# A change to a kernel

A Trainium2 kernel in Tile. Each change is traced through the code before it is run; then its result is given, and at the end why.

## The inputs

From the reference program:

~~~python
D_MODEL = 1024
BATCH = 1
SEQ = 512
DEPTH = 2
N_MIXERS = 2
N_Q_HEADS = 8
N_KV_HEADS = 2
HEAD_DIM = D_MODEL // N_Q_HEADS
Q_PER_KV = N_Q_HEADS // N_KV_HEADS
ROT_DIM = HEAD_DIM // 4
ROPE_THETA = 500000.0
WINDOW = 128
BLOCK = 128
D_RNN = 3 * D_MODEL // 2
N_RNN_BLOCKS = 16
RNN_BLOCK_W = D_RNN // N_RNN_BLOCKS
CONV_W = 4
CONV_LEFT = 2
LRU_C = 8.0
D_FF = 4 * D_MODEL
DN_ALPHA = (2.0 * DEPTH) ** 0.25
DN_BETA = (8.0 * DEPTH) ** -0.25
LN_EPS = 1e-5
ADA_INIT = 0.5
N_ATTN_LAYERS = (DEPTH + N_MIXERS - 1) // N_MIXERS
N_RNN_LAYERS = DEPTH // N_MIXERS
kernel_name = "hybrid_swa_rglru_adaln_deepnorm_encoder"
_drawn_inputs = setup_inputs
def setup_inputs(seed: int = 0) -> dict:
    key = jax.random.key(seed)
    ks = jax.random.split(key, 24)
    nrm = lambda k, shape, s: jax.random.normal(k, shape, jnp.float32) * s
    u = jax.random.uniform(ks[17], (N_RNN_LAYERS, 2, D_RNN), jnp.float32, 0.9, 0.999)
    s_lam = u ** (1.0 / LRU_C)
    lam = jnp.log(s_lam) - jnp.log1p(-s_lam)
    return {
        "x": nrm(ks[0], (BATCH, SEQ, D_MODEL), 1.0),
        "c": nrm(ks[1], (BATCH, D_MODEL), 1.0),
        "ada_w": nrm(ks[2], (DEPTH, 2, D_MODEL, 3 * D_MODEL), ADA_INIT * D_MODEL ** -0.5),
        "ada_b": nrm(ks[3], (DEPTH, 2, 3 * D_MODEL), 0.01),
        "ln_g": 1.0 + nrm(ks[4], (DEPTH, 2, D_MODEL), 0.02),
        "ln_b": nrm(ks[5], (DEPTH, 2, D_MODEL), 0.02),
        "attn_w_in": nrm(ks[6], (N_ATTN_LAYERS, D_MODEL, (N_Q_HEADS + 2 * N_KV_HEADS) * HEAD_DIM), D_MODEL ** -0.5),
        "attn_w_out": nrm(ks[7], (N_ATTN_LAYERS, N_Q_HEADS * HEAD_DIM, D_MODEL), DN_BETA * (N_Q_HEADS * HEAD_DIM) ** -0.5),
        "attn_sinks": nrm(ks[8], (N_ATTN_LAYERS, N_Q_HEADS), 1.0),
        "rnn_w_in": nrm(ks[9], (N_RNN_LAYERS, D_MODEL, 2 * D_RNN), D_MODEL ** -0.5),
        "rnn_conv_w": nrm(ks[10], (N_RNN_LAYERS, CONV_W, D_RNN), CONV_W ** -0.5),
        "rnn_conv_b": nrm(ks[11], (N_RNN_LAYERS, D_RNN), 0.01),
        "rnn_w_a": nrm(ks[12], (N_RNN_LAYERS, 2, N_RNN_BLOCKS, RNN_BLOCK_W, RNN_BLOCK_W), RNN_BLOCK_W ** -0.5),
        "rnn_b_a": nrm(ks[13], (N_RNN_LAYERS, 2, D_RNN), 0.01),
        "rnn_w_x": nrm(ks[14], (N_RNN_LAYERS, 2, N_RNN_BLOCKS, RNN_BLOCK_W, RNN_BLOCK_W), RNN_BLOCK_W ** -0.5),
        "rnn_b_x": nrm(ks[15], (N_RNN_LAYERS, 2, D_RNN), 0.01),
        "rnn_lam": lam,
        "rnn_w_out": nrm(ks[16], (N_RNN_LAYERS, D_RNN, D_MODEL), DN_BETA * D_RNN ** -0.5),
        "mlp_w1": nrm(ks[18], (DEPTH, D_MODEL, D_FF), D_MODEL ** -0.5),
        "mlp_w2": nrm(ks[19], (DEPTH, D_FF, D_MODEL), DN_BETA * D_FF ** -0.5),
    }
def setup_inputs(seed=0):
    import zlib
    import numpy as np
    out = dict(_drawn_inputs(seed))
    spreads = {}
    factors = {'attn_sinks': 8.0, 'rnn_conv_b': 3.113, 'rnn_b_a': 64.0, 'rnn_b_x': 30.086}
    for name, (base, spread) in spreads.items():
        noise = np.random.default_rng([zlib.crc32(name.encode()), seed]).standard_normal(out[name].shape)
        drawn = base * np.exp(spread * noise) if base else spread * noise
        out[name] = __import__('jax').numpy.asarray(drawn.astype(out[name].dtype))
    for name, factor in factors.items():
        out[name] = (out[name] * factor).astype(out[name].dtype)
    return out
~~~

## The kernel

This version passes the check below. Parts that the changes do not touch are left out, as marked.

~~~python
import math
from contextlib import ExitStack
import numpy as np
import concourse.bass as bass
import concourse.tile as tile
from concourse import mybir
F32 = mybir.dt.float32
F32R = mybir.dt.float32r
AF = mybir.ActivationFunctionType
ALU = mybir.AluOpType
D = 1024
S = 512
KT = 8
TB = 4
NH = 8
D_RNN = 1536
D_FF = 4096
BW = 96
ALPHA = 4.0 ** 0.25
EPS = 1e-5
QSCALE = 128 ** -0.5
THETA = 500000.0
N_WQ = 8
N_ATTN = N_WQ + 2 + 3 + 8
N_MLP = 64
U_ATTN = 0
U_MLP0 = U_ATTN + N_ATTN
U_RNN = U_MLP0 + N_MLP
N_RNN = 24 + 8 + 12
U_MLP1 = U_RNN + N_RNN
N_UNITS = U_MLP1 + N_MLP
def rnn_perm():
    perm = []
    for g in range(4):
        for j in range(3):
            b = 4 * g + j
            perm += list(range(b * BW, b * BW + BW))
            lo = (4 * g + 3) * BW + 32 * j
            perm += list(range(lo, lo + 32))
    return np.array(perm)
# ... lines 41 to 56 left out
def pack(inp):
# ... lines 58 to 72 left out
    W = np.zeros((N_UNITS, 128, 1024), x.dtype)
# ... lines 74 to 82 left out
    def mtile(w, m):
        return w.reshape(-1, 128, w.shape[1])[:, :, m * 128 : (m + 1) * 128].transpose(1, 0, 2).reshape(128, -1)
    def kpair(w, k, fh):
        return (
            w[k * 128 : (k + 2) * 128, fh * 512 : (fh + 1) * 512].reshape(2, 128, 512).transpose(1, 0, 2).reshape(128, 1024)
        )
# ... lines 89 to 105 left out
    ga, gx = f["rnn_w_a"][0], f["rnn_w_x"][0]
    for i, s in enumerate(rnn_schedule()):
        u = U_RNN + i
        if s[0] == "xr":
            W[u] = mtile(wx, 3 * s[1] + s[2])
        elif s[0] == "gate":
            W[u] = mtile(wg, 3 * s[1] + s[2])
        elif s[0] == "g":
            g, d = s[1], s[2]
            for kind, w in ((0, ga), (1, gx)):
                for j in range(4):
                    o = (kind * 4 + j) * BW
                    W[u, :BW, o : o + BW] = w[d, 4 * g + j]
        else:
            _, c, fh, kp = s
            W[u] = kpair(wo, c * 6 + 2 * kp, fh)
    out["W"] = W
    cols = [f["rnn_conv_w"][0][j][perm].reshape(12, 128).T for j in range(4)]
    cols.append(f["rnn_conv_b"][0][perm].reshape(12, 128).T)
    cols += [f["rnn_lam"][0][d][perm].reshape(12, 128).T for d in range(2)]
    out["rcols"] = np.ascontiguousarray(np.stack(cols, 1))
    gb = np.zeros((128, 4, 16), x.dtype)
    for d in range(2):
        gb[:BW, 2 * d] = f["rnn_b_a"][0][d].reshape(16, BW).T
        gb[:BW, 2 * d + 1] = f["rnn_b_x"][0][d].reshape(16, BW).T
    out["gb"] = gb
    out["sinks"] = np.ascontiguousarray(np.broadcast_to(f["attn_sinks"][0], (128, NH)))
    inv = (THETA ** (-np.arange(0, 32, 2, dtype=np.float64) / 32)).astype(np.float32)
    ang = (np.arange(S, dtype=np.float32)[:, None] * inv[None]).astype(np.float64)
    cs, sn = np.cos(ang).T, np.sin(ang).T
    out["rope"] = np.stack([np.concatenate([cs, cs]), np.concatenate([-sn, sn])], 1).astype(np.float32)
    q, kk = np.arange(128)[:, None], np.arange(384)[None]
    out["mask"] = np.where((kk >= q) & (kk <= q + 256), 0.0, -1e30).astype(np.float32)
    out["ident"] = np.eye(128, dtype=np.float32)
    return out
class Kernel:
    def __init__(self, nc, tc, I, O, ctx):
        self.nc, self.tc, self.I, self.O = nc, tc, I, O
        self.sb = ctx.enter_context(tc.tile_pool(name="sb", bufs=1))
        self.sm = ctx.enter_context(tc.tile_pool(name="sm", bufs=3))
        self.pp = ctx.enter_context(tc.tile_pool(name="pp", bufs=8, space=bass.MemoryType.PSUM))
        self.dr = ctx.enter_context(tc.tile_pool(name="dr", bufs=1, space=bass.MemoryType.DRAM))
        t = self.region
        self.NW, self.NR = 6, 4
        self.w = [t(f"w{i}", 2048) for i in range(self.NW)]
        self.raw = [t(f"raw{i}", 1024) for i in range(self.NR)]
        self.ht = t("ht", 8192)
        self.hid = [t(f"hid{i}", 512) for i in range(16)]
        self.xb = [t(f"xb{i}", 1024) for i in range(TB)]
        self.rows = [t(f"row{i}", 1024) for i in range(5)]
        self.ex = [t(f"ex{i}", 512) for i in range(17)]
        self.ident = t("ident", 128)
        self.free_w = list(range(self.NW))
        self.free_r = list(range(self.NR))
        self.unit_slot, self.unit_raw = {}, {}
        self.next_dma = self.next_conv = 0
        self.limit = N_UNITS
        self.bgq = []
        self.n_conv = 0
        self.modes = ["AV"]
        self.banned = None
    def region(self, name, n):
        return self.sb.tile([128, n], F32, tag=name, name=name)
    def renew(self, kind, idx):
        n = {"hid": 512, "xb": 1024, "ex": 512, "w": 2048}[kind]
        for i in idx:
            getattr(self, kind)[i] = self.region(f"{kind}{i}", n)
    def small(self, tag, n=4):
        return self.sm.tile([128, n], F32, tag=tag, name=tag)
    def ps(self):
        return self.pp.tile([128, 512], F32, tag="ps", name="ps")
    def unit_cols(self, u):
        if u < N_WQ and u % 2 == 1:
            return 128, 768
        if U_RNN <= u < U_MLP1 and self.rseq[u - U_RNN][0] == "g":
            return BW, 768
        return 128, 1024
    def dma_unit(self):
        u = self.next_dma
        if u >= self.limit or not self.free_r:
            return False
        r = self.free_r.pop(0)
        self.unit_raw[u] = r
        p, n = self.unit_cols(u)
        self.nc.sync.dma_start(out=self.raw[r][:p, :n], in_=self.I["W"][u, :p, :n])
        self.next_dma += 1
        return True
    def conv_unit(self):
        u = self.next_conv
        if u >= self.next_dma or not self.free_w:
            return False
        r = self.unit_raw[u]
        s = self.free_w.pop(0)
        self.unit_slot[u] = s
        p, n = self.unit_cols(u)
        src = self.raw[r][:p, :n]
        hi = self.w[s][:p, :n].bitcast(F32R)
        lo = self.w[s][:p, 1024 : 1024 + n].bitcast(F32R)
        mode = self.modes[self.n_conv % len(self.modes)]
        if mode[0] == "A":
            self.nc.scalar.copy(out=hi, in_=src)
        elif mode[0] == "V":
            self.nc.vector.tensor_copy(out=hi, in_=src)
        else:
            self.nc.gpsimd.tensor_scalar(out=hi, in0=src, scalar1=1.0, scalar2=None, op0=ALU.mult)
        eng = self.nc.vector if mode[1] == "V" else self.nc.gpsimd
        eng.tensor_tensor(out=lo, in0=src, in1=hi.bitcast(F32), op=ALU.subtract)
        self.free_r.append(r)
        self.next_conv += 1
        self.n_conv += 1
        return True
    def prep(self, last, ahead=2):
        while self.next_conv <= min(last + ahead, self.limit - 1):
            while self.next_dma <= self.next_conv:
                assert self.dma_unit()
            if not self.conv_unit():
                break
        assert self.next_conv > last or last >= self.limit
        while self.next_dma < self.limit and self.next_dma <= last + ahead + self.NR and len(self.free_r) > self.keep_raw:
            self.dma_unit()
    keep_raw = 0
    def done(self, u):
        s = self.unit_slot.pop(u)
        if s != self.banned:
            self.free_w.append(s)
    def W(self, u, a, b, p=128):
        t = self.w[self.unit_slot[u]]
        return t[:p, a:b].bitcast(F32R), t[:p, 1024 + a : 1024 + b].bitcast(F32R)
    def mm3(self, out, l, r, start, stop):
        mm = self.nc.tensor.matmul
        (lh, ll), (rh, rl) = l, r
        mm(out, lhsT=lh, rhs=rh, start=start, stop=False, skip_group_check=True)
        mm(out, lhsT=lh, rhs=rl, start=False, stop=False, skip_group_check=True)
        mm(out, lhsT=ll, rhs=rh, start=False, stop=stop, skip_group_check=True)
    def split(self, src, hi, lo, f32=None):
        self.nc.scalar.copy(out=hi, in_=src)
        self.nc.vector.tensor_tensor(out=lo, in0=src, in1=hi.bitcast(F32), op=ALU.subtract)
    def HT(self, k, lo=0, hi=512):
        a = k * 512
        return self.ht[:, a + lo : a + hi].bitcast(F32R), self.ht[:, 4096 + a + lo : 4096 + a + hi].bitcast(F32R)
    def HID(self, k, lo=0, hi=512):
        return self.hid[2 * k][:, lo:hi].bitcast(F32R), self.hid[2 * k + 1][:, lo:hi].bitcast(F32R)
    def bg(self, n=1):
        for _ in range(n):
            if self.bgq:
                self.bgq.pop(0)()
    def flush_bg(self):
        while self.bgq:
            self.bg()
    def gemv_tasks(self, idx, part, acc, dst, sink_row=None, red=None):
        nc = self.nc
        state = {}
        def load(k):
            def f():
                if k < KT:
                    assert self.free_r
                    r = self.free_r.pop(0)
                    state[k] = r
                    nc.sync.dma_start(
                        out=self.raw[r][:, :], in_=self.I["adaw"][idx, k * 128 : (k + 1) * 128, part * D : (part + 1) * D]
                    )
                if k == 0:
                    nc.gpsimd.memset(acc, 0.0)
                    nc.sync.dma_start(out=acc[0:1, :], in_=self.I["adab"][idx : idx + 1, part * D : (part + 1) * D])
                if k > 0:
                    r = state.pop(k - 1)
                    nc.vector.scalar_tensor_tensor(
                        out=acc, in0=self.raw[r][:, :], scalar=self.sc[:, k - 1 : k], in1=acc, op0=ALU.mult, op1=ALU.add
                    )
                    self.free_r.append(r)
            return f
        def reduce():
            for h in range(2):
                c = slice(h * 512, h * 512 + 512)
                t = dst[:, c] if dst is not None else red[h][:, :]
                nc.gpsimd.partition_all_reduce(t, acc[:, c], 128, bass.bass_isa.ReduceOp.add)
                if sink_row is not None:
                    nc.sync.dma_start(out=self.mods[sink_row : sink_row + 1, c], in_=t[0:1, :])
        return [load(k) for k in range(KT + 1)] + [reduce]
    def load_ln_rows(self, i):
        nc = self.nc
        nc.sync.dma_start(out=self.rows[1][:, :], in_=self.I["lng"][i].partition_broadcast(128))
        nc.sync.dma_start(out=self.rows[2][:, :], in_=self.I["lnb"][i].partition_broadcast(128))
    def mod_rows(self, tmp):
        v = self.nc.vector
        r = self.rows
        v.scalar_tensor_tensor(out=tmp, in0=r[3][:, :], scalar=1.0, in1=r[2][:, :], op0=ALU.add, op1=ALU.mult)
        v.tensor_tensor(out=r[4][:, :], in0=r[4][:, :], in1=tmp, op=ALU.add)
        v.scalar_tensor_tensor(out=r[3][:, :], in0=r[3][:, :], scalar=1.0, in1=r[1][:, :], op0=ALU.add, op1=ALU.mult)
    def evac(self, t, fh, psum, first, final):
        nc = self.nc
        c0 = fh * 512
        xs = self.xb[t][:, c0 : c0 + 512]
        tmp = self.ex[14 + (t & 1)][:, :] if final else self.ex[1 + 2 * (t & 1)][:, :]
        nc.vector.scalar_tensor_tensor(
            out=tmp, in0=self.rows[0][:, c0 : c0 + 512], scalar=1.0, in1=psum[:, :], op0=ALU.add, op1=ALU.mult
        )
        if first:
            nc.vector.scalar_tensor_tensor(out=xs, in0=xs, scalar=ALPHA, in1=tmp, op0=ALU.mult, op1=ALU.add)
        elif final:
            nc.vector.tensor_tensor(out=xs, in0=xs, in1=tmp, op=ALU.add)
        else:
            nc.gpsimd.tensor_tensor(out=xs, in0=xs, in1=tmp, op=ALU.add)
        if final:
            if fh == 0:
                self.st[t] = self.small(f"st{t}", 12)
            nc.vector.bn_stats(out=self.st[t][:, fh * 6 : fh * 6 + 6], in_=xs)
    def ln_block(self, t, last=False):
        nc = self.nc
        v = nc.vector
        xs = self.xb[t][:, :]
        mv = self.small("mv", 8)
        v.bn_aggr(out=mv[:, 0:2], in_=self.st[t][:, :].rearrange("p (a b) -> p a b", a=2))
        nc.scalar.activation(out=mv[:, 2:3], in_=mv[:, 1:2], func=AF.Sqrt, bias=self.eps[:, 0:1])
        v.tensor_scalar(out=mv[:, 3:4], in0=mv[:, 1:2], scalar1=EPS, scalar2=None, op0=ALU.add)
        v.reciprocal(out=mv[:, 4:5], in_=mv[:, 2:3])
        v.scalar_tensor_tensor(out=mv[:, 5:6], in0=mv[:, 4:5], scalar=mv[:, 3:4], in1=mv[:, 4:5], op0=ALU.mult, op1=ALU.mult)
        v.tensor_scalar(out=mv[:, 5:6], in0=mv[:, 5:6], scalar1=-0.5, scalar2=1.5, op0=ALU.mult, op1=ALU.add)
        v.tensor_tensor(out=mv[:, 6:7], in0=mv[:, 4:5], in1=mv[:, 5:6], op=ALU.mult)
        mu, rstd = mv[:, 0:1], mv[:, 6:7]
        for fh in range(2):
# ... lines 327 to 329 left out
            h = self.ex[4 * (t & 1) + 2 * fh][:, :]
            g, b = (self.rows[1], self.rows[2]) if last else (self.rows[3], self.rows[4])
            v.scalar_tensor_tensor(out=u, in0=xh, scalar=mu, in1=g[:, c], op0=ALU.subtract, op1=ALU.mult)
            v.scalar_tensor_tensor(out=h, in0=u, scalar=rstd, in1=b[:, c], op0=ALU.mult, op1=ALU.add)
            if last:
                nc.sync.dma_start(out=self.O[t * 128 : t * 128 + 128, c], in_=h)
                continue
            pt = self.ps()
# ... lines 338 to 349 left out
    def warm_sqrt(self):
        s = self.small("warm", 1)
        self.nc.scalar.activation(out=s, in_=self.eps[:, 0:1], func=AF.Sqrt)
    def m_tiles(self, units, sink, nsplit):
        i = 0
        while i < len(units):
# ... lines 356 to 359 left out
            for half in range(2 if n > 1 else 1):
                lo, hi = (half * 256, half * 256 + 256) if n > 1 else (0, 512)
                for u, p in zip(grp, tiles):
                    for k in range(KT):
                        self.mm3(p[:, lo:hi], self.W(u, k * 128, k * 128 + 128), self.HT(k, lo, hi), k == 0, k == KT - 1)
                    if half == 1 or n == 1:
                        sink(u, p)
                        self.done(u)
# ... lines 368 to 370 left out
    def out_tiles(self, u0, npair, act, sink, t_outer):
        us = [u0 + i for i in range(npair)]
        if not t_outer:
            tiles = [self.ps() for _ in range(TB)]
            for kp in range(npair):
                u = us[kp]
# ... lines 377 to 392 left out
        for t in range(TB):
            p = self.ps()
            for kp in range(npair):
                self.prep(us[kp], ahead=max(0, min(2, us[0] + self.NW - 1 - us[kp])))
                for i in range(2):
                    k = 2 * kp + i
                    self.mm3(
                        p[:, :], act(k, t * 128, t * 128 + 128), self.W(us[kp], i * 512, i * 512 + 512), k == 0, k == 2 * npair - 1
                    )
                if t == TB - 1:
                    self.done(us[kp])
            sink(t, p)
    def setup(self):
        nc, I = self.nc, self.I
        t = self.region
        self.rseq = rnn_schedule()
        self.sc = t("sc", 8)
        self.eps = t("eps", 1)
        self.ones = t("ones", 1)
        self.ab0 = t("ab0", 16)
        self.sinks = t("sinks", 8)
        self.rc = t("rc", 84)
        self.gb = t("gb", 64)
        self.s8 = t("s8", 48)
        self.st = {}
        self.mods = self.dr.tile([4, 1024], F32, tag="mods", name="mods")
        cT, sg = self.small("cT", 8), self.small("sg", 8)
        nc.sync.dma_start(out=cT, in_=I["cT"])
        nc.sync.dma_start(out=self.ab0[:, :], in_=I["ab0"].rearrange("p a b -> p (a b)"))
        nc.gpsimd.memset(self.eps, EPS)
        nc.gpsimd.memset(self.ones, 1.0)
        nc.scalar.activation(out=sg, in_=cT, func=AF.Sigmoid)
        nc.vector.tensor_tensor(out=self.sc[:, :], in0=cT, in1=sg, op=ALU.mult)
    def late_consts(self):
        nc, I = self.nc, self.I
        nc.sync.dma_start(out=self.ident[:, :], in_=I["ident"])
        nc.sync.dma_start(out=self.sinks[:, :], in_=I["sinks"])
    def rope_split(self, psum, hi, lo, tmp, sw):
        nc = self.nc
        nc.scalar.copy(out=tmp, in_=psum)
        r = tmp[0:32]
        nc.vector.stream_shuffle(out=sw[0:32], in_=r, mask=[(i + 16) % 32 for i in range(32)])
        e = nc.gpsimd
        e.tensor_tensor(out=sw[0:32], in0=sw[0:32], in1=self.sin, op=ALU.mult)
        e.tensor_tensor(out=r, in0=r, in1=self.cos, op=ALU.mult)
        e.tensor_tensor(out=r, in0=r, in1=sw[0:32], op=ALU.add)
        nc.scalar.copy(out=hi, in_=tmp)
        nc.vector.tensor_tensor(out=lo, in0=tmp, in1=hi.bitcast(F32), op=ALU.subtract)
    def attn(self):
        nc, I = self.nc, self.I
        v = nc.vector
        hid = self.hid
        def OT(h, lo=0, hi=512):
            if h < 4:
                return self.HID(h, lo, hi)
            a = (h - 4) * 1024
            return self.ht[:, a + lo : a + hi].bitcast(F32R), self.ht[:, a + 512 + lo : a + 512 + hi].bitcast(F32R)
        def KTt(kv, lo, hi):
            return self.HID(4 + kv, lo, hi)
        def V(t, lo, hi):
            return hid[12 + t][:, lo:hi].bitcast(F32R), hid[12 + t][:, 256 + lo : 256 + hi].bitcast(F32R)
        def Q(h, lo, hi):
            a = self.ex[2 * (h % 5)], self.ex[2 * (h % 5) + 1]
            return a[0][:, lo:hi].bitcast(F32R), a[1][:, lo:hi].bitcast(F32R)
        qf = [self.ex[10], self.ex[11]]
        sw = [self.rows[4][:, 0:512], self.rows[4][:, 512:1024]]
        self.cos, self.sin = self.rows[3][0:32, 0:512], self.rows[3][0:32, 512:1024]
        mask = self.ex[12][:, 0:384]
        acc0 = [self.rows[0][:, 0:512], self.rows[0][:, 512:1024]]
        cols = self.region("cols", 16)
        def ada_chunk(j):
            acc = acc0[j % 2]
            for kk in range(4):
                r = self.free_r.pop(0)
                nc.sync.dma_start(out=self.raw[r][:, :], in_=I["ada0"][4 * j + kk])
                for i in range(2):
                    k = 2 * kk + i
                    src = self.raw[r][:, i * 512 : i * 512 + 512]
                    if k == 0:
                        v.tensor_scalar(out=acc, in0=src, scalar1=self.sc[:, 0:1], scalar2=None, op0=ALU.mult)
                    else:
                        v.scalar_tensor_tensor(out=acc, in0=src, scalar=self.sc[:, k : k + 1], in1=acc, op0=ALU.mult, op1=ALU.add)
                self.free_r.append(r)
        def mod_cols(j):
            acc = acc0[j % 2]
# ... lines 478 to 495 left out
        tiles = []
# ... lines 497 to 540 left out
        def PT(j, n):
            t, hi, lo = pt_at[j]
            return self.xb[t][:, hi : hi + n].bitcast(F32R), self.xb[t][:, lo : lo + n].bitcast(F32R)
        n_s = [0]
        srings = [self.xb[3][:, 0:384], self.xb[3][:, 512:896], self.ex[13][:, 0:384], self.ex[14][:, 0:384]]
        def sring():
            n_s[0] += 1
            return srings[n_s[0] % 4]
# ... lines 549 to 574 left out
            def transposes(b, s, j0):
                for i in range(s.shape[1] // 128):
                    j = j0 + i
                    if j not in pj:
                        pj[j] = self.ps()
                    o = b * 128 - q_lo[j]
                    nc.tensor.transpose(pj[j][:, o : o + 128], s[:, i * 128 : i * 128 + 128], self.ident[:, :])
            def put(j):
                hi, lo = PT(j, pt_n[j])
                self.split(pj[j][:, : pt_n[j]], hi, lo)
# ... lines 585 to 597 left out
        for h in range(3):
# ... lines 599 to 606 left out
            self.bg(3)
        self.bgq += self.gemv_tasks(1, 1, accv, self.rows[3]) + self.gemv_tasks(1, 0, accv, self.rows[4])
        self.load_ln_rows(0)
        for h in range(3, 8):
# ... lines 611 to 613 left out
        for t in range(TB):
            nc.sync.dma_start(out=self.xb[t][:, :], in_=I["x"][:, t, :])
        self.renew("ex", range(10))
        self.flush_bg()
        self.mod_rows(accv)
        self.keep_raw = 0
        self.warm_sqrt()
        self.out_tiles(uo, 4, OT, lambda t, p: self.evac(t, 0, p, True, False) or self.stats(t, 0), False)
        self.out_tiles(uo + 4, 4, OT, self.last_sink(first=True), True)
    def stats(self, t, fh):
        xs = self.xb[t][:, fh * 512 : fh * 512 + 512]
        if fh == 0:
            self.st[t] = self.small(f"st{t}", 12)
        self.nc.vector.bn_stats(out=self.st[t][:, fh * 6 : fh * 6 + 6], in_=xs)
    def last_sink(self, first=False, last=False):
        def f(t, p):
            self.evac(t, 1, p, first, False if first else True)
            if first:
                self.stats(t, 1)
            self.ln_block(t, last)
        return f
    def mlp(self, u0, nsplit, last):
        nc = self.nc
        for c in range(4):
            b = u0 + c * 16
            def sink(u, p, b=b):
                i = u - b
                r = self.ex[12 + (i & 1)]
                hi, lo = self.HID(i)
                nc.scalar.activation(out=r[:, :], in_=p[:, :], func=AF.Relu)
                nc.scalar.activation(out=hi, in_=r[:, :], func=AF.Square)
                q = self.ex[5 + 2 * (i & 1)]
                nc.vector.tensor_tensor(out=q[:, :], in0=r[:, :], in1=r[:, :], op=ALU.mult)
                nc.vector.tensor_tensor(out=lo, in0=q[:, :], in1=hi.bitcast(F32), op=ALU.subtract)
            self.m_tiles([b + m for m in range(8)], sink, nsplit if c == 0 else 0)
            fin = c == 3
            self.out_tiles(b + 8, 4, self.HID, lambda t, p: self.evac(t, 0, p, c == 0, fin), False)
            if fin:
                self.warm_sqrt()
                self.out_tiles(b + 12, 4, self.HID, self.last_sink(last=last), True)
            else:
                self.out_tiles(b + 12, 4, self.HID, lambda t, p: self.evac(t, 1, p, c == 0, False), False)
    def load_mods(self, gate, shift, scale, ln, tmp):
        nc = self.nc
        self.load_ln_rows(ln)
        nc.sync.dma_start(out=self.rows[0][:, :], in_=self.mods[gate].partition_broadcast(128))
        if scale is not None:
            nc.sync.dma_start(out=self.rows[3][:, :], in_=self.mods[scale].partition_broadcast(128))
            nc.sync.dma_start(out=self.rows[4][:, :], in_=self.mods[shift].partition_broadcast(128))
            self.mod_rows(tmp)
    def rnn_cols(self):
        nc, I = self.nc, self.I
        v = nc.vector
        nc.sync.dma_start(out=self.rc[:, :], in_=I["rcols"].rearrange("p a b -> p (a b)"))
        nc.sync.dma_start(out=self.gb[:, :], in_=I["gb"].rearrange("p a b -> p (a b)"))
        lam = self.rc[:, 60:84]
        e, s, s2, p, m = (self.ex[10][:, 24 * i : 24 * i + 24] for i in range(5))
        nc.scalar.activation(out=e, in_=lam, func=AF.Abs)
        nc.scalar.activation(out=e, in_=e, func=AF.Exp, scale=-1.0)
        v.tensor_scalar(out=s, in0=e, scalar1=2.0, scalar2=None, op0=ALU.add)
        v.reciprocal(out=s, in_=s)
        v.tensor_tensor(out=s, in0=s, in1=e, op=ALU.mult)
        v.tensor_tensor(out=s2, in0=s, in1=s, op=ALU.mult)
        n = 8
        v.tensor_scalar(out=p, in0=s2, scalar1=1.0 / (2 * n + 1), scalar2=1.0 / (2 * n - 1), op0=ALU.mult, op1=ALU.add)
        for i in range(n - 2, -1, -1):
            v.tensor_tensor(out=p, in0=p, in1=s2, op=ALU.mult)
            v.tensor_scalar(out=p, in0=p, scalar1=1.0 / (2 * i + 1), scalar2=None, op0=ALU.add)
        v.tensor_tensor(out=p, in0=p, in1=s, op=ALU.mult)
        v.tensor_scalar(out=m, in0=lam, scalar1=-1.0, scalar2=0.0, op0=ALU.mult, op1=ALU.max)
        v.scalar_tensor_tensor(out=p, in0=p, scalar=2.0, in1=m, op0=ALU.mult, op1=ALU.add)
        v.tensor_scalar(out=self.s8[:, 0:24], in0=p, scalar1=-8.0, scalar2=None, op0=ALU.mult)
        v.tensor_scalar(out=self.s8[:, 24:48], in0=p, scalar1=8.0, scalar2=None, op0=ALU.mult)
    def rnn(self, nsplit):
        nc = self.nc
        v, gp, act = nc.vector, nc.gpsimd, nc.scalar
        ex, rows = self.ex, self.rows
        rc = self.rc
        NW = self.NW
# ... lines 693 to 695 left out
        XC = [ex[j] for j in range(3)]
        XCH = [ex[3 + j] for j in range(3)]
        XCL = [ex[6 + j] for j in range(3)]
        GEL = [ex[9 + j] for j in range(3)]
        pool = [rows[i][:, h * 512 : h * 512 + 512] for i in range(5) for h in range(2)] + [ex[12][:, :], ex[13][:, :]]
        RI = {(d, kind, j): pool[(d * 2 + kind) * 3 + j] for d in range(2) for kind in range(2) for j in range(3)}
        TH = []
        A2 = [self.acc2[:, 0:512], self.acc2[:, 512:1024]]
        DH, DL = self.hid[12][:, :], self.hid[13][:, :]
        def Y(k, lo=0, hi=512):
            if k < 6:
                return self.HID(k, lo, hi)
            return self.HT(k - 6, lo, hi)
        def gel(g, j):
            return GEL[j][:, :] if g < 3 else xr[j]
        def xr_tiles(g, ns):
            u0 = at["xr", g]
            self.m_tiles([u0 + i for i in range(3)], lambda u, p: act.copy(out=xr[u - u0], in_=p[:, :]), ns)
        def gate_tiles(g):
            u0 = at["gate", g]
            def sink(u, p):
                act.activation(out=gel(g, u - u0), in_=p[:, :], func=AF.Gelu_apprx_tanh)
            self.m_tiles([u0 + i for i in range(3)], sink, 0)
# ... lines 719 to 751 left out
        items = [(d, j) for j in range(3) for d in range(2)]
# ... lines 753 to 781 left out
        at = {}
# ... lines 783 to 807 left out
        self.load_mods(0, 1, 2, 2, self.acc2)
        self.banned = None
        self.renew("w", [NW - 1])
        self.free_w.append(NW - 1)
        self.renew("ex", range(3, 9))
        for c in range(2):
            for fh in range(2):
                u0 = at["out", c, fh]
                f = lambda k, lo, hi: Y(c * 6 + k, lo, hi)
                if c == 1 and fh == 1:
                    self.warm_sqrt()
                    self.out_tiles(u0, 3, f, self.last_sink(), True)
                else:
                    self.out_tiles(u0, 3, f, lambda t, p: self.evac(t, fh, p, c == 0, c == 1), False)
    def build(self, stop=99):
        self.acc2 = self.region("acc2", 1024)[:, :]
        self.setup()
        self.attn()
        if stop == 1:
            return self.dump()
        acc, red = self.acc2, self.ex[8:10]
        self.bgq += self.gemv_tasks(1, 2, acc, self.rows[0])
        self.bgq += self.gemv_tasks(2, 1, acc, self.rows[3]) + self.gemv_tasks(2, 0, acc, self.rows[4])
        self.bgq.append(lambda: self.load_ln_rows(1))
        self.bgq.append(lambda: self.mod_rows(acc))
        for row, (idx, part) in enumerate(((2, 2), (3, 0), (3, 1), (3, 2))):
            self.bgq += self.gemv_tasks(idx, part, acc, None, row, red)
        self.bgq.append(self.rnn_cols)
        self.keep_raw, self.bg_rate = 2, 2
        self.mlp(U_MLP0, 2, False)
        assert not self.bgq
        self.keep_raw = 0
        if stop == 2:
            return self.dump()
        self.rnn(2)
        if stop == 3:
            return self.dump()
        self.renew("hid", range(14, 16))
        self.load_mods(3, None, None, 3, self.acc2)
        self.mlp(U_MLP1, 2, True)
    def dump(self):
        for t in range(4):
            self.nc.sync.dma_start(out=self.O[t * 128 : t * 128 + 128, :], in_=self.xb[t][:, :])
def kernel(**inputs):
    import concourse.bacc as bacc
    from concourse.bass_utils import run_bass_kernel_spmd
    arrays = pack(inputs)
    nc = bacc.Bacc("TRN2", target_bir_lowering=False, num_devices=1)
    I = {
        k: nc.dram_tensor(f"in_{k}", a.shape, mybir.dt.from_np(a.dtype), kind="ExternalInput").ap() for k, a in arrays.items()
    }
    O = nc.dram_tensor("out_y", (S, D), F32, kind="ExternalOutput").ap()
    with tile.TileContext(nc) as tc, ExitStack() as ctx:
        Kernel(nc, tc, I, O, ctx).build()
    r = run_bass_kernel_spmd(nc, [{f"in_{k}": a for k, a in arrays.items()}], core_ids=[0])
    return r.results[0]["out_y"].reshape(1, S, D)
~~~

## The check

Each version is built for the chip and then run in the instruction-level simulator with its race detector on. The run must end, and the outputs must be finite and agree with the reference within bounds. A version can fail by a data race, a semaphore race, a deadlock, NaN or inf, wrong values, a read of memory that it has not written, or a refusal by the build. The simulator fills memory that was never written with NaN and refuses most reads of bytes that still belong to an earlier tile. Tile gives a tile its slot at its first write; tiles of one tag take their slots in the order in which the code first writes them, while other ready work may be reordered; a deadlock over slots is found when the kernel is built.

## Change 1, to the kernel above

~~~diff
--- before.py
+++ after.py
@@ -138,13 +138,278 @@
     out["mask"] = np.where((kk >= q) & (kk <= q + 256), 0.0, -1e30).astype(np.float32)
     out["ident"] = np.eye(128, dtype=np.float32)
     return out
+class Tile_:
+    def __init__(self, kind, tag, n):
+        self.kind, self.tag, self.n = kind, tag, n
+        self.real = None
+    def __getitem__(self, key):
+        return View(self, 0, 128, np.arange(self.n), ())[key]
+class View:
+    def __init__(self, tile_, p0, p1, cols, ops):
+        self.tile, self.p0, self.p1, self.cols, self.ops = tile_, p0, p1, cols, ops
+    @property
+    def shape(self):
+        return (self.p1 - self.p0,) + self.cols.shape
+    def __getitem__(self, key):
+        if not isinstance(key, tuple):
+            key = (key,)
+        a, b, _ = key[0].indices(self.p1 - self.p0)
+        cols = self.cols[key[1:]] if len(key) > 1 else self.cols
+        return View(self.tile, self.p0 + a, self.p0 + b, cols, self.ops + (("i", key),))
+    def rearrange(self, pat, **kw):
+        cols = self.cols.reshape(next(iter(kw.values())), -1)
+        return View(self.tile, self.p0, self.p1, cols, self.ops + (("r", pat, kw),))
+    def bitcast(self, dt):
+        return View(self.tile, self.p0, self.p1, self.cols, self.ops + (("b", dt),))
+    def partition_broadcast(self, n):
+        return View(self.tile, self.p0, self.p1, self.cols, self.ops + (("pb", n),))
+    def mask(self):
+        g = -(-self.tile.n // 32)
+        m = 0
+        for c in np.unique(self.cols // g):
+            m |= 1 << int(c)
+        out = 0
+        for q in range(self.p0 // 32, (self.p1 + 31) // 32):
+            out |= m << (40 * q)
+        return out
+    def get(self):
+        v = self.tile.real[:, :]
+        for op in self.ops:
+            if op[0] == "i":
+                v = v[op[1]]
+            elif op[0] == "r":
+                v = v.rearrange(op[1], **op[2])
+            elif op[0] == "pb":
+                v = self.tile.real[0].partition_broadcast(op[1])
+            else:
+                v = v.bitcast(op[1])
+        return v
+class Op:
+    __slots__ = ("eng", "fn", "args", "kw", "cost", "prio", "deps", "users", "ndep", "table", "psum", "end", "start", "lat", "idx", "nbytes", "ins")
+TABLES = {"Exp": 1, "Tanh": 1, "Sigmoid": 2, "Sqrt": 3, "Gelu_apprx_tanh": 4}
+class Program:
+    N_PSUM = 8
+    SEM = 70
+    def __init__(self):
+        self.ops, self.hist, self.offset = [], {}, 0
+        self.psum_left = {}
+        for e in ("tensor", "scalar", "vector", "gpsimd", "sync"):
+            setattr(self, e, Engine(self, e))
+    def add(self, eng, fn, args, kw):
+        writes, reads = [], []
+        first = fn in ("matmul", "transpose", "memset", "partition_all_reduce")
+        for i, a in enumerate(args):
+            if isinstance(a, Tile_):
+                raise TypeError
+            if isinstance(a, View):
+                (writes if first and i == 0 else reads).append(a)
+        for k, a in kw.items():
+            if isinstance(a, View):
+                (writes if k in ("out", "accum_out") else reads).append(a)
+        op = Op()
+        op.idx = len(self.ops)
+        op.eng, op.fn, op.args, op.kw = eng, fn, args, kw
+        op.prio = op.idx + self.offset
+        op.deps, op.users = set(), []
+        op.psum = {v.tile for v in reads + writes if v.tile.kind == "ps"}
+        for t in op.psum:
+            self.psum_left[t] = self.psum_left.get(t, 0) + 1
+        for vs, wr in ((reads, False), (writes, True)):
+            for v in vs:
+                key = v.tile if v.tile.kind == "ps" else (v.tile.kind, v.tile.tag)
+                m = v.mask()
+                h = self.hist.setdefault(key, [])
+                keep = []
+                for o, om, ow in h:
+                    if (om & m) and (wr or ow) and o is not op:
+                        op.deps.add(o)
+                    if wr and o is not op:
+                        om &= ~m
+                    if om:
+                        keep.append((o, om, ow))
+                keep.append((op, m, wr))
+                self.hist[key] = keep
+        self.price(op, reads, writes)
+        self.ops.append(op)
+    def price(self, op, reads, writes):
+        n = 1
+        w = writes[0] if writes else reads[0]
+        for d in w.shape[1:]:
+            n *= d
+        op.table, op.lat, op.nbytes = 0, self.SEM, 0
+        ps = any(v.tile.kind == "ps" for v in reads)
+        aps = sum(isinstance(op.kw.get(k), View) for k in ("scalar1", "scalar2", "scalar", "bias", "scale", "accum_out"))
+        if op.eng == "tensor":
+            op.cost = 109 if op.fn == "transpose" else max(60, n * 0.4167 + 3)
+        elif op.eng == "scalar":
+            op.cost = n * 0.833 + (51 if ps else 94) + 93 * aps
+            op.table = TABLES.get(op.kw["func"].name, 0) if "func" in op.kw else 0
+        elif op.eng == "vector":
+            if op.fn in ("tensor_scalar", "tensor_copy") and not ps:
+                op.cost = n * 0.52 + 60 + 60 * aps
+            else:
+                op.cost = n * 1.042 + 65 + (60 if aps else 0)
+        elif op.eng == "gpsimd":
+            op.cost = {"memset": n * 0.85, "tensor_scalar": n * 1.05 + 105, "partition_all_reduce": n * 7.0}.get(op.fn, n * 2.105 + 147)
+        else:
+            p = w.shape[0]
+            op.nbytes = p * n * 4
+            op.cost = 60
+        op.end = op.start = None
+    def schedule(self):
+        import heapq
+        for op in self.ops:
+            op.ndep = len(op.deps)
+            for d in op.deps:
+                d.users.append(op)
+        first_use = {}
+        for op in self.ops:
+            for t in op.psum:
+                first_use.setdefault(t, len(first_use))
+        waiting_ps = sorted(first_use.values())
+        import bisect
+        allocated, left, free = set(), dict(self.psum_left), self.N_PSUM
+        bank_at = [0.0] * self.N_PSUM
+        engines = ("tensor", "scalar", "vector", "gpsimd", "sync")
+        now = {e: 0.0 for e in engines}
+        table = 0
+        dma_free = 0.0
+        pend = {e: [] for e in engines}
+        avail = {e: [] for e in engines}
+        order = []
+        def push(op):
+            t = 0.0
+            for d in op.deps:
+                t = max(t, d.end + (0 if d.eng == op.eng and op.eng != "sync" else d.lat))
+            heapq.heappush(pend[op.eng], (t, op.prio, op.idx, op))
+        for op in self.ops:
+            if op.ndep == 0:
+                push(op)
+        total = len(self.ops)
+        while len(order) < total:
+            best = None
+            for e in engines:
+                p, a = pend[e], avail[e]
+                if not p and not a:
+                    continue
+                if not a or (p and p[0][0] <= now[e]):
+                    if not a:
+                        now_e = max(now[e], p[0][0])
+                    else:
+                        now_e = now[e]
+                    while p and p[0][0] <= now_e:
+                        t, pr, ix, op = heapq.heappop(p)
+                        heapq.heappush(a, (pr, ix, op, t))
+                skipped, pick = [], None
+                while a:
+                    it = heapq.heappop(a)
+                    op = it[2]
+                    new = [t for t in op.psum if t not in allocated]
+                    if new:
+                        oldest = waiting_ps[0] if waiting_ps else None
+                        need = len(new)
+                        if free < need or (free - need < 1 and first_use[new[0]] != oldest):
+                            skipped.append(it)
+                            if len(skipped) > 60:
+                                break
+                            continue
+                    pick = it
+                    break
+                if pick is not None and e == "scalar" and pick[2].table not in (0, table):
+                    alt = []
+                    while a and len(alt) < 40:
+                        it = heapq.heappop(a)
+                        alt.append(it)
+                        if it[2].table in (0, table) and it[0] < pick[0] + 400 and not any(t not in allocated for t in it[2].psum):
+                            alt[-1], pick = pick, it
+                            break
+                    for it in alt:
+                        heapq.heappush(a, it)
+                for it in skipped:
+                    heapq.heappush(a, it)
+                if pick is None:
+                    if pend[e] :
+                        t = max(now[e], pend[e][0][0])
+                        cand = (t, None, e)
+                        if best is None or cand[0] < best[0]:
+                            best = (t, "idle", e, None)
+                    continue
+                st = max(now[e], pick[3])
+                heapq.heappush(a, pick)
+                if best is None or st < best[0] or (st == best[0] and best[1] == "idle"):
+                    best = (st, "run", e, pick)
+            if best is None:
+                raise RuntimeError("no instruction can run: PSUM")
+            st, what, e, it = best
+            if what == "idle":
+                if now[e] >= st:
+                    t, pr, ix, op = heapq.heappop(pend[e])
+                    heapq.heappush(avail[e], (pr, ix, op, t))
+                else:
+                    now[e] = st
+                continue
+            a = avail[e]
+            a.remove(it)
+            heapq.heapify(a)
+            op = it[2]
+            for t in op.psum:
+                if t not in allocated:
+                    allocated.add(t)
+                    free -= 1
+                    waiting_ps.remove(first_use[t])
+                    st = max(st, bank_at.pop(0))
+            cost = op.cost
+            if e == "scalar" and op.table not in (0, table):
+                table = op.table
+                cost += 1283
+            op.start = st
+            if e == "sync":
+                now[e] = st + op.cost
+                b = max(st + 1600, dma_free)
+                dma_free = b + max(op.nbytes / 352.0, 60)
+                op.end = dma_free + 150
+            else:
+                op.end = st + cost
+                now[e] = op.end
+            order.append(op)
+            for t in op.psum:
+                left[t] -= 1
+                if left[t] == 0:
+                    free += 1
+                    bank_at.append(op.end + self.SEM)
+                    bank_at.sort()
+            for u in op.users:
+                u.ndep -= 1
+                if u.ndep == 0:
+                    push(u)
+        order.sort(key=lambda o: (o.start, o.idx))
+        return order
+    def emit(self, nc, tc, pools):
+        fix = lambda a: self.real(a, pools)
+        with tc.manual_schedule():
+            for op in self.schedule():
+                args = [fix(a) for a in op.args]
+                kw = {k: fix(a) for k, a in op.kw.items()}
+                op.ins = getattr(getattr(nc, op.eng), op.fn)(*args, **kw)
+    def real(self, a, pools):
+        if not isinstance(a, View):
+            return a
+        t = a.tile
+        if t.real is None:
+            pool = pools[t.kind]
+            shape = [1, t.n] if t.kind == "dr" else [128, t.n]
+            tag = "ps" if t.kind == "ps" else t.tag
+            t.real = pool.tile(shape, F32, tag=tag, name=tag)
+        return a.get()
+class Engine:
+    def __init__(self, prog, name):
+        self.prog, self.name = prog, name
+    def __getattr__(self, fn):
+        return lambda *a, **k: self.prog.add(self.name, fn, a, k)
 class Kernel:
-    def __init__(self, nc, tc, I, O, ctx):
-        self.nc, self.tc, self.I, self.O = nc, tc, I, O
-        self.sb = ctx.enter_context(tc.tile_pool(name="sb", bufs=1))
-        self.sm = ctx.enter_context(tc.tile_pool(name="sm", bufs=3))
-        self.pp = ctx.enter_context(tc.tile_pool(name="pp", bufs=8, space=bass.MemoryType.PSUM))
-        self.dr = ctx.enter_context(tc.tile_pool(name="dr", bufs=1, space=bass.MemoryType.DRAM))
+    def __init__(self, I, O):
+        self.nc, self.I, self.O = Program(), I, O
+        self.n_small = {}
         t = self.region
         self.NW, self.NR = 6, 4
         self.w = [t(f"w{i}", 2048) for i in range(self.NW)]
@@ -165,15 +430,16 @@
         self.modes = ["AV"]
         self.banned = None
     def region(self, name, n):
-        return self.sb.tile([128, n], F32, tag=name, name=name)
+        return Tile_("sb", name, n)
     def renew(self, kind, idx):
         n = {"hid": 512, "xb": 1024, "ex": 512, "w": 2048}[kind]
         for i in idx:
             getattr(self, kind)[i] = self.region(f"{kind}{i}", n)
     def small(self, tag, n=4):
-        return self.sm.tile([128, n], F32, tag=tag, name=tag)
+        i = self.n_small[tag] = self.n_small.get(tag, -1) + 1
+        return self.region(f"{tag}_{i % 3}", n)[:, :]
     def ps(self):
-        return self.pp.tile([128, 512], F32, tag="ps", name="ps")
+        return Tile_("ps", "ps", 512)
     def unit_cols(self, u):
         if u < N_WQ and u % 2 == 1:
             return 128, 768
@@ -280,7 +546,7 @@
                 t = dst[:, c] if dst is not None else red[h][:, :]
                 nc.gpsimd.partition_all_reduce(t, acc[:, c], 128, bass.bass_isa.ReduceOp.add)
                 if sink_row is not None:
-                    nc.sync.dma_start(out=self.mods[sink_row : sink_row + 1, c], in_=t[0:1, :])
+                    nc.sync.dma_start(out=self.mods[sink_row][0:1, c], in_=t[0:1, :])
         return [load(k) for k in range(KT + 1)] + [reduce]
     def load_ln_rows(self, i):
         nc = self.nc
@@ -415,12 +681,12 @@
         self.gb = t("gb", 64)
         self.s8 = t("s8", 48)
         self.st = {}
-        self.mods = self.dr.tile([4, 1024], F32, tag="mods", name="mods")
+        self.mods = [Tile_("dr", f"mods{i}", 1024) for i in range(4)]
         cT, sg = self.small("cT", 8), self.small("sg", 8)
         nc.sync.dma_start(out=cT, in_=I["cT"])
         nc.sync.dma_start(out=self.ab0[:, :], in_=I["ab0"].rearrange("p a b -> p (a b)"))
-        nc.gpsimd.memset(self.eps, EPS)
-        nc.gpsimd.memset(self.ones, 1.0)
+        nc.gpsimd.memset(self.eps[:, :], EPS)
+        nc.gpsimd.memset(self.ones[:, :], 1.0)
         nc.scalar.activation(out=sg, in_=cT, func=AF.Sigmoid)
         nc.vector.tensor_tensor(out=self.sc[:, :], in0=cT, in1=sg, op=ALU.mult)
     def late_consts(self):
@@ -656,10 +922,10 @@
     def load_mods(self, gate, shift, scale, ln, tmp):
         nc = self.nc
         self.load_ln_rows(ln)
-        nc.sync.dma_start(out=self.rows[0][:, :], in_=self.mods[gate].partition_broadcast(128))
+        nc.sync.dma_start(out=self.rows[0][:, :], in_=self.mods[gate][0:1, :].partition_broadcast(128))
         if scale is not None:
-            nc.sync.dma_start(out=self.rows[3][:, :], in_=self.mods[scale].partition_broadcast(128))
-            nc.sync.dma_start(out=self.rows[4][:, :], in_=self.mods[shift].partition_broadcast(128))
+            nc.sync.dma_start(out=self.rows[3][:, :], in_=self.mods[scale][0:1, :].partition_broadcast(128))
+            nc.sync.dma_start(out=self.rows[4][:, :], in_=self.mods[shift][0:1, :].partition_broadcast(128))
             self.mod_rows(tmp)
     def rnn_cols(self):
         nc, I = self.nc, self.I
@@ -848,6 +1114,17 @@
     def dump(self):
         for t in range(4):
             self.nc.sync.dma_start(out=self.O[t * 128 : t * 128 + 128, :], in_=self.xb[t][:, :])
+def launch(nc, I, O, stop=99):
+    k = Kernel(I, O)
+    k.build(stop)
+    with tile.TileContext(nc) as tc, ExitStack() as ctx:
+        pools = {
+            "sb": ctx.enter_context(tc.tile_pool(name="sb", bufs=1)),
+            "ps": ctx.enter_context(tc.tile_pool(name="pp", bufs=8, space=bass.MemoryType.PSUM)),
+            "dr": ctx.enter_context(tc.tile_pool(name="dr", bufs=1, space=bass.MemoryType.DRAM)),
+        }
+        k.nc.emit(nc, tc, pools)
+    return k.nc
 def kernel(**inputs):
     import concourse.bacc as bacc
     from concourse.bass_utils import run_bass_kernel_spmd
@@ -857,7 +1134,6 @@
         k: nc.dram_tensor(f"in_{k}", a.shape, mybir.dt.from_np(a.dtype), kind="ExternalInput").ap() for k, a in arrays.items()
     }
     O = nc.dram_tensor("out_y", (S, D), F32, kind="ExternalOutput").ap()
-    with tile.TileContext(nc) as tc, ExitStack() as ctx:
-        Kernel(nc, tc, I, O, ctx).build()
+    launch(nc, I, O)
     r = run_bass_kernel_spmd(nc, [{f"in_{k}": a for k, a in arrays.items()}], core_ids=[0])
     return r.results[0]["out_y"].reshape(1, S, D)
~~~

### Trace

1. The hunks in order.
- Hunk 1 adds `Tile_`, `View`, `Program`, `Engine`: instructions are recorded, given dependencies from column masks, reordered by `schedule`, then emitted under `tc.manual_schedule()`. Touches every tile; PSUM tag `ps` (8 slots); real tiles made lazily in `real`. `Kernel.__init__` loses its pools, `sm` (bufs=3) among them.
- Hunk 2: `region` and `ps` return `Tile_`; `small` becomes a new `Tile_` with tag `{tag}_{i % 3}` in `sb` (bufs=1).
- Hunk 3: the store into `mods` goes to `mods[sink_row][0:1, c]`.
- Hunk 4: `mods` becomes four DRAM tiles [1,1024]; the `eps` and `ones` memsets take `[:, :]`.
- Hunk 5: `load_mods` broadcasts from `mods[i][0:1, :]`.
- Hunks 6 and 7: `launch` records first, then opens pools `sb`, `pp`, `dr` and emits.

2. Recording. Is each operand classed correctly? `first` marks argument 0 of matmul, transpose, memset and partition_all_reduce as written; `out` and `accum_out` are written; all other views are read. Positional `Tile_` raises `TypeError`; the two memsets that passed bare regions are rewritten, and `small` returns `[:, :]`. In `gemv_tasks`, `dst[:, c]`, `red[h][:, :]` and `acc` are views. An accumulating matmul counts as a write only, but `(om & m) and (wr or ow)` chains it to the previous write, so k = 0..7 stay in order.

3. Masks. For n = 512, g = 16, 32 bits per quadrant; for n = 8192, g = 256; for n = 8, g = 1. The shift of 40 per quadrant holds 32 bits. `om &= ~m` drops an older access only where the new write has just taken a dependency on it, so ordering survives by chain. Every printed boundary (128, 256, 384, 512, 768) falls on granules except in `ht` (128 against 256) and `rnn_cols` (24 against 16); rounding there is outward and only adds edges.

4. The final sort. Can `order.sort(key=(o.start, o.idx))` put a user before its producer? `push` gives t ≥ d.end > d.start, since every cost is positive, and st ≥ that t. True dependencies stay in emitted order.

5. The `mods` path. `mods[r][0:1, c]` replays `real[:, :][(0:1, c)]` on shape [1,1024], in bounds. The broadcast uses `real[0].partition_broadcast(128)`, the whole row. Rows 0..3 are written by `reduce` (h = 0, 1) during the first MLP; `load_mods(0, 1, 2, ...)` and `load_mods(3, ...)` read them later under the same key `("dr", "mods{i}")`. Written before read.

6. PSUM slots. The model admits a new tile only with `free ≥ need`, and its first use starts at `bank_at.pop(0)`, at or after the last user's end plus 70. emitted order at most 8 `ps` tiles are live, and the users of the tile whose bank it takes precede the ninth tile's first write. The `free - need < 1` reserve keeps one bank for the oldest waiting tile; `out_tiles` with `t_outer` False holds 4 at once. Whether the model ever raises "no instruction can run" depends on left-out lines (head, scores, conv, gates); not guessed.

7. Same-bank access by two engines. `split` has ScalarE read `src`, then VectorE read `src` and `hi`; the second depends on the first through `hi`. The Trainium skill, "PSUM — Partial Sum Buffer", counts two engines on one bank and quadrant as a collision, reads included. The waits come from Tile's tracking at emission, not from the model. What `manual_schedule` keeps of that the Trainium skill does not say, so this stays a possible fault, not a shown one.

8. Several tiles under one SBUF tag. Before the change each `renew` or `small` tile was a new tile whose first write came after all uses of the older one in code order. Now `hist` is keyed `(kind, tag)`, so old and new tiles are one history and ordering is per overlapping mask only, while `real` still calls `pool.tile(..., tag=tag)` once per `Tile_`, in a pool with bufs=1. The new tile takes the one slot at its first write and needs the older tile released, which needs all of its accessors. Question: can a new tile's first write be emitted before an access of the old tile that it does not overlap?

9. Test on `small`. `mv` for t = 0..3 gets `mv_0, mv_1, mv_2, mv_0`. The new `mv_0` is first written by `bn_aggr(out=mv[:, 0:2])`, bits 0 and 1. It depends on old readers of columns 0 and 1 (`mu`, the Sqrt, the EPS add). It does not depend on readers of `rstd = mv[:, 6:7]`. In the printed lines the last `rstd` reader, `out=h` at fh = 1, follows the last `mu` reader on VectorE. It has lower `prio`, and block t+3's `bn_aggr` comes three output tiles later, so it is very probably emitted first, but no edge forces it; lines 338 to 349 are left out. `st{t}` uses its ring once per sublayer, far apart.

10. Test on `renew("w", [NW - 1])`. The new `w5` is first written in `conv_unit` by `scalar.copy(out=hi)`, `w[s][:128, :1024]`, for an RNN "out" unit. Edges reach only old accesses of columns 0..1023. Old accesses of columns 1024..2047 are unconstrained until the `lo` write. The slot is banned and renewed in `rnn`; what the old tile holds there is in left-out lines 693 to 807.

11. Test on `renew("ex", range(10))` and `renew("ex", range(3, 9))` and `renew("hid", ...)`. The printed first writes are whole tiles: `tmp = ex[1 + 2*(t & 1)][:, :]`, `h = ex[...][:, :]`, `HID(i)` over 0:512. A whole-tile write depends on every old access, so these close.

12. Following step 10. `prep` runs `ahead=3`, and the model starts a conversion once its raw DMA and overlapping readers end, so the `hi` copy is pulled as early as the first half allows. Any old access of the second half modelled later is emitted after it. With the order fixed by hand, the ScalarE copy waits for the slot; the slot waits for those accesses; any of them on ScalarE, or depending on a ScalarE instruction emitted behind the copy, cannot run. With the order fixed under `tc.manual_schedule()`, nothing on ScalarE overtakes the blocked copy. That is a cycle over a slot, found at build.

13. Weighing. Recording, `mods` and true dependencies close. The defect in the printed lines is the mismatch of step 8: edges per column mask, slots per whole tile with bufs=1. It bites where a first write is partial: `w5` above all, `mv_*` less likely. Its form is a slot cycle at build, met before any run; a read of an earlier tile's bytes or a PSUM race would come only afterwards. Whether the inversion occurs rests on modelled times and left-out lines, so the forecast is a deadlock, with a pass as the main alternative.

Verdict before the run: it deadlocks (chance of passing: 35 in 100).

### Result

The version deadlocked.

~~~text
DeadlockException: Deadlock detected!
Tile w5_5832 (needed by I-5833, InstTensorCopy from kernel.py::393) is waiting for a slot of tag 'w5' (without tag= or offset=, a tile's tag is its name) of pool 'sb' (bufs=1); all of that tag's slots are held by w5_4498.
If the tiles on a line above must be live at the same time, raise bufs= for their tag or give some of them another tag.
  line 1137, in kernel: launch(nc, I, O)
  line 1120, in launch: with tile.TileContext(nc) as tc, ExitStack() as ctx:
~~~

## Trying a fix

Step 8 found the fault, and step 10 its place: w5_5832, wanted by I-5833, needs the one slot (bufs=1) while w5_4498 keeps unfinished accesses outside the new write's mask. Every access of a new Tile_ in `sb` must follow the whole older tile of its tag; add covers all tags there.

~~~diff
--- before.py
+++ after.py
@@ -193,4 +193,5 @@
     def __init__(self):
         self.ops, self.hist, self.offset = [], {}, 0
+        self.held = {}
         self.psum_left = {}
         for e in ("tensor", "scalar", "vector", "gpsimd", "sync"):
@@ -220,4 +221,8 @@
                 m = v.mask()
                 h = self.hist.setdefault(key, [])
+                held = self.held.get(key)
+                if held is None or held[0] is not v.tile:
+                    held = self.held[key] = (v.tile, {o for o, _, _ in h if o is not op})
+                op.deps |= held[1]
                 keep = []
                 for o, om, ow in h:
~~~

The snapshot in held holds every surviving access of the older tile, and accesses dropped from hist precede one of these by chain. Every access of the new tile takes these edges, so w5, mv_* and st* can claim the slot only after its last use. The edges point backward in recording order. Risks are a modelled PSUM stall from later conversions and a hidden PSUM or race fault; neither shows in printed lines, so a pass is more likely. Chance of passing: 76 in 100.

The patched version passed the check.

The run confirms that edges from the whole older tile remove the slot deadlock; it does not show which old access stood behind the copy, and the patched version was not run on a chip. The patch cures the fault for the check. It gives up only modelled overlap between two tiles of one tag, which one slot cannot grant. The `held` lines also cover `mv_*` and `st*`, which no run tested alone.

## Why change 1 failed

Tile's rule decides: a tile takes its slot at its first write, and with one slot the older tile must have had all its accesses by then. A partial first write therefore needs edges from columns that it does not touch. Before the change Tile saw the instructions in code order, with every use of the older tile ahead of the new tile's first write, so no such edge had to be recorded.

On a chip. The build stops while the instructions are being ordered, so no program exists and nothing reaches a chip.

The trace in hindsight. Step 8 decided it, and steps 10 and 12 located `w5`. Step 10 left the old tile's contents to left-out lines, and step 12 supposed the late second-half access without seeing it. Both took the copy to be `scalar.copy` on ScalarE, as the printed `modes` gives; the message prints `InstTensorCopy` without an engine. Step 6's doubt is settled for these versions: `schedule` returned an order in the failing version, since the build reached Tile's exit, and in the patched version, which passed with the added edges. Step 7's possible PSUM fault was not reached in the failing run, and the check of the patched version reported none, with `emit` unchanged. Step 9's `mv` gap was never reported, and the `held` lines close it.

To carry over. When a change reorders instructions with its own dependency tracking and tiles of one tag reuse a slot, check that a new tile's first write, above all a partial one, is ordered after every access of the older tile whose slot it takes, not only the overlapping ones. With bufs=1 that is always the tile before it.
